# A change to a kernel

A Trainium2 kernel in Tile. Each change is traced through the code before it is run; then its result is given, and at the end why.

## The inputs

From the reference program:

~~~python
D_MODEL = 1024
BATCH = 1
SEQ = 256
DEPTH = 2
N_A_LAYERS = (DEPTH + 1) // 2
N_B_LAYERS = DEPTH - N_A_LAYERS
HEAD_DIM = 64
MEM_HEADS = 4
MEM_WIDTH = MEM_HEADS * HEAD_DIM
PRIMARY_WIDTH = D_MODEL - MEM_WIDTH
B_HEADS = PRIMARY_WIDTH // HEAD_DIM
CONV_CH = PRIMARY_WIDTH
CONV_WIDTH = 31
D_FF = 256 * ((8 * D_MODEL // 3 + 255) // 256)
MOBA_BLOCK = 256
MOBA_TOPK = 3
Q_CHUNK = 16
ROPE_THETA = 500000.0
ROPE_DIM = HEAD_DIM // 4
EPS = 1e-6
kernel_name = 'conformer_conv_moba_yoco_hybrid'
_drawn_inputs = setup_inputs
def setup_inputs(seed: int = 0) -> dict:
    key = jax.random.key(seed)
    it = iter(jax.random.split(key, 64))
    def w(shape, fan_in):
        return jax.random.normal(next(it), shape, jnp.float32) * fan_in ** -0.5
    def gain(shape):
        return 1.0 + 0.01 * jax.random.normal(next(it), shape, jnp.float32)
    def bias(shape):
        return 0.01 * jax.random.normal(next(it), shape, jnp.float32)
    x = jax.random.normal(next(it), (BATCH, SEQ, D_MODEL), jnp.float32)
    mem = jax.random.normal(next(it), (BATCH, 256, D_MODEL), jnp.float32)
    offsets = jax.random.randint(next(it), (BATCH, 1), 0, 8192, dtype=jnp.int32)
    positions = (offsets + jnp.arange(SEQ, dtype=jnp.int32)[None, :]).astype(jnp.int32)
    return {
        'x': x, 'mem': mem, 'positions': positions,
        'ffn1_norm_g': gain((DEPTH, D_MODEL)),
        'ffn1_w_gate': w((DEPTH, D_MODEL, D_FF), D_MODEL),
        'ffn1_w_up': w((DEPTH, D_MODEL, D_FF), D_MODEL),
        'ffn1_w_down': w((DEPTH, D_FF, D_MODEL), D_FF),
        'mix_norm_g': gain((DEPTH, D_MODEL)),
        'mem_norm_g': gain((DEPTH, D_MODEL)),
        'w_mem_kv': w((DEPTH, D_MODEL, 2 * MEM_WIDTH), D_MODEL),
        'mem_q_norm_g': gain((DEPTH, HEAD_DIM)),
        'mem_k_norm_g': gain((DEPTH, HEAD_DIM)),
        'w_o': w((DEPTH, PRIMARY_WIDTH + MEM_WIDTH, D_MODEL), PRIMARY_WIDTH + MEM_WIDTH),
        'ffn2_norm_g': gain((DEPTH, D_MODEL)),
        'ffn2_w_gate': w((DEPTH, D_MODEL, D_FF), D_MODEL),
        'ffn2_w_up': w((DEPTH, D_MODEL, D_FF), D_MODEL),
        'ffn2_w_down': w((DEPTH, D_FF, D_MODEL), D_FF),
        'a_w_in': w((N_A_LAYERS, D_MODEL, 2 * CONV_CH + MEM_WIDTH), D_MODEL),
        'a_dw_kernel': w((N_A_LAYERS, CONV_WIDTH, 1, CONV_CH), CONV_WIDTH),
        'a_dw_bias': bias((N_A_LAYERS, CONV_CH)),
        'a_ln_g': gain((N_A_LAYERS, CONV_CH)),
        'a_ln_b': bias((N_A_LAYERS, CONV_CH)),
        'kv_norm_g': gain((D_MODEL,)),
        'w_kv': w((D_MODEL, 2 * PRIMARY_WIDTH), D_MODEL),
        'k_norm_g': gain((HEAD_DIM,)),
        'b_w_in': w((N_B_LAYERS, D_MODEL, PRIMARY_WIDTH + MEM_WIDTH), D_MODEL),
        'b_q_norm_g': gain((N_B_LAYERS, HEAD_DIM)),
    }
def setup_inputs(seed=0):
    import zlib
    import numpy as np
    out = dict(_drawn_inputs(seed))
    spreads = {}
    factors = {'ffn1_norm_g': 8.0,
     'mix_norm_g': 8.0,
     'mem_norm_g': 8.0,
     'mem_q_norm_g': 8.0,
     'mem_k_norm_g': 8.0,
     'ffn2_norm_g': 8.0,
     'a_dw_bias': 35.936,
     'a_ln_g': 64.0,
     'a_ln_b': 64.0,
     'kv_norm_g': 34.272,
     'k_norm_g': 35.813,
     'b_q_norm_g': 38.359}
    for name, (base, spread) in spreads.items():
        noise = np.random.default_rng([zlib.crc32(name.encode()), seed]).standard_normal(out[name].shape)
        drawn = base * np.exp(spread * noise) if base else spread * noise
        out[name] = __import__('jax').numpy.asarray(drawn.astype(out[name].dtype))
    for name, factor in factors.items():
        out[name] = (out[name] * factor).astype(out[name].dtype)
    return out
~~~

## The kernel

This version passes the check below. Parts that the changes do not touch are left out, as marked.

~~~python
from contextlib import ExitStack
import numpy as np
import concourse.bass as bass
import concourse.tile as tile
from concourse import mybir
from concourse._compat import with_exitstack
F32 = mybir.dt.float32
F32R = mybir.dt.float32r
BF16 = mybir.dt.bfloat16
I32 = mybir.dt.int32
AF = mybir.ActivationFunctionType
ALU = mybir.AluOpType
AX = mybir.AxisListType
P = 128
DM = 1024
KD = DM // P
SEQ = 256
# ... lines 18 to 20 left out
HD = 64
MEM_HEADS = 4
MW = MEM_HEADS * HD
# ... lines 24 to 31 left out
EPS = 1e-6
SCALE = HD ** -0.5
CH = 2048
HC = 1024
# ... lines 36 to 84 left out
V_FFN1, V_MIX, V_MEM, V_FFN2, V_KV = 0, 16, 32, 48, 64
# ... lines 86 to 98 left out
def tile_kernel(ctx: ExitStack, tc: tile.TileContext, w, xT, memT, pos, vec, hg, const, wave, bias, taps, out):
    nc = tc.nc
    cp = ctx.enter_context(tc.tile_pool(name="cp", bufs=1))
    wp = ctx.enter_context(tc.tile_pool(name="wp", bufs=3))
    yp = ctx.enter_context(tc.tile_pool(name="yp", bufs=2))
    tp = ctx.enter_context(tc.tile_pool(name="tp", bufs=2))
    ps = ctx.enter_context(tc.tile_pool(name="ps", bufs=2, space=bass.MemoryType.PSUM))
    cst = cp.tile([P, NCONST], F32, name="cst")
    vt = cp.tile([P, NV], F32, name="vt")
    gt = cp.tile([P, NG * HD], F32, name="gt")
    pt = cp.tile([P, NT], I32, name="pt")
    x = cp.tile([P, KD, SEQ], F32, name="x")
    mT = cp.tile([P, KD, SEQ], F32, name="mT", tag="t8k")
    ident = cst[:, C_ID:C_ID + P]
    busy = cp.tile([P, 512], BF16, name="busy")
    nc.vector.memset(busy, 1.0)
    pw = ps.tile([P, 512], F32, name="pw", tag="sc", bufs=2)
    for i in range(WARM):
# ... lines 117 to 122 stand in the diff
    q = HC // 2
    for tiles, cols in ((slice(0, 1), slice(0, q)), (slice(1, 2), slice(q, HC)), (slice(2, 4), slice(HC, CH)),
                        (slice(4, KD), None)):
        nc.sync.dma_start(x[:, tiles], xT[:, tiles])
        if cols is not None:
            nc.sync.dma_start(raw0[:, cols], w[0][:, cols])
    nc.scalar.activation(warm, onec, AF.Silu)
    mhalf = cp.tile([P, 16], F32, name="mhalf")
    nc.vector.memset(mhalf, -0.5)
    state = {"chunk": 0, "half": 0, "raw": None, "order": "", "last": {}, "between": None, "made": [], "low_at": 0}
    def behind(i, other):
        tc.add_manual_dep(i.ins, other.ins.name,
                          mybir.DependencyInfo(mybir.DependencyClass.NoSync, mybir.DependencyReason.DATA),
                          reason="issue order")
    def in_order(engine, i):
        last = state["last"].get(engine)
        if engine in state["order"] and last is not None:
            behind(i, last)
        state["last"][engine] = i
# ... lines 142 to 148 left out
    def tables(func):
        behind(A(nc.scalar.activation(warm, onec, func)), state["func"])
    def mmul(*a, **k):
        return in_order("P", nc.tensor.matmul(*a, **k))
    def transp(*a, **k):
        i = in_order("P", nc.tensor.transpose(*a, **k))
        if state["between"] is not None:
            behind(i, state["between"])
            state["between"] = i
    def load_chunk(n):
        if n == 0:
            return raw0
        raw = wp.tile([P, CH], F32, name=f"raw{n}", tag="raw", bufs=3)
# ... lines 162 to 167 left out
    def half_hi():
# ... lines 169 to 172 left out
        wh = wp.tile([P, HC], F32R, name=f"wh{n}_{h}", tag="wh", bufs=4)
        wl = wp.tile([P, HC + P], F32R, name=f"wl{n}_{h}", tag="wl", bufs=4)[:, state["low_at"]:state["low_at"] + HC]
        state["chunk"], state["half"] = (n, 1) if h == 0 else (n + 1, 0)
        q = HC // 2 if n < 2 else HC
        parts = [slice(c, c + q) for c in range(0, HC, q)]
        def hi(s):
            state["act"] = nc.scalar.activation(wh[:, s], raw[:, s], AF.Copy)
            return state["act"]
        def lo(s):
            state["dve"] = nc.vector.tensor_tensor(wl[:, s], raw[:, s], wh[:, s].bitcast(F32), op=ALU.subtract)
            return state["dve"]
        return wh, wl, parts, hi, lo
    def half_chunk():
        if state["made"]:
            return state["made"].pop(0)
        wh, wl, parts, hi, lo = half_hi()
        for s in parts:
# ... lines 190 to 197 left out
    def mm3(o, wt, y, k, first, last, **kw):
        h, l = wt
        i = mmul(o, h, y[:, k, 0], start=first, stop=False, **kw)
        mmul(o, h, y[:, k, 1], start=False, stop=False, **kw)
        mmul(o, l, y[:, k, 0], start=False, stop=last, **kw)
        return i
    def mm2(o, wt, y, k, first, last, turn=None):
        h, l = wt
        a = mmul(o, h, y[:, k].rearrange("p a s -> p (a s)"), start=first, stop=False)
        if turn is not None:
            state["between"] = a
            turn()
            last_turn, state["between"] = state["between"], None
        b = mmul(o[:, :SEQ], l, y[:, k, 0], start=False, stop=last)
        if turn is not None:
            behind(b, last_turn)
# ... lines 214 to 216 left out
    def mm_group2(o, y, turns):
        for k, wt in enumerate(tiles_of(1)):
            mm2(o, wt, y, k, k == 0, k == KD - 1, turns.get(k))
    def both_halves(name, o, tag):
        c = tp.tile([P, SEQ], F32, name=name + "c", tag="cvq")
        nc.scalar.activation(c, o[:, SEQ:], AF.Copy)
        a = tp.tile([P, SEQ], F32, name=name, tag=tag)
        nc.vector.tensor_tensor(a, o[:, :SEQ], c, op=ALU.add)
        return a
    def mm3_tok(o, wh, wl, y, t, k, c, first, last):
        s = slice(t * P, (t + 1) * P)
        mmul(o, y[:, k, 0, s], wh[:, c], start=first, stop=False)
        mmul(o, y[:, k, 0, s], wl[:, c], start=False, stop=False)
        mmul(o, y[:, k, 1, s], wh[:, c], start=False, stop=last)
    def psum(name, tag="mm", bufs=4):
        return ps.tile([P, 512], F32, name=name, tag=tag, bufs=bufs)
# ... lines 233 to 236 left out
    def scaled_split(y, src, k, g, on_dve=False):
        yh, yl = y[:, :, 0], y[:, :, 1]
        if on_dve:
            h = nc.vector.tensor_scalar(yh[:, k], src, vt[:, g + k:g + k + 1], None, op0=ALU.mult)
        else:
            h = nc.scalar.activation(yh[:, k], src, AF.Copy, scale=vt[:, g + k:g + k + 1])
        return h, nc.vector.scalar_tensor_tensor(yl[:, k], src, vt[:, g + k:g + k + 1], yh[:, k].bitcast(F32),
                                                 op0=ALU.mult, op1=ALU.subtract)
    def square_sum(name, acc, src, first, adder=nc.gpsimd):
        if first:
            nc.scalar.activation(acc, src, AF.Square)
        else:
            sq = tp.tile([P, SEQ], F32, name=name, tag="sq")
            nc.scalar.activation(sq, src, AF.Square)
            adder.tensor_tensor(acc, acc, sq, op=ALU.add)
    def mean_cols(name, acc):
        pr = psum(name + "p", "aux", 2)
        for i in range(NT):
            mmul(pr[:, i:i + 1], acc[:, i * P:(i + 1) * P], onec, start=True, stop=True)
        v = tp.tile([P, NT], F32, name=name + "v", tag="rv")
        nc.vector.tensor_scalar(v, pr[:, :NT], EPS, None, op0=ALU.add)
        state["stat"] = state["last"]["P"]
        return v
    def rstd_cols(name, acc):
        v = mean_cols(name, acc)
        r = tp.tile([P, NT], F32, name=name, tag="rc", bufs=3)
        nc.gpsimd.tensor_tensor(r, v, mhalf[:, :NT], op=ALU.pow)
        return r
    def query_eps(name, v):
        e = cp.tile([P, NT], F32, name=name, tag="qe")
        nc.vector.tensor_scalar(e, v, HD * EPS, None, op0=ALU.mult)
        return e
    def bcast_rows(name, r):
        pb = psum(name + "p", "aux", 2)
        for i in range(NT):
            transp(pb[:, i * P:(i + 1) * P], r[:, i:i + 1].to_broadcast([P, P]), ident)
        state["rows"] = state["last"]["P"]
        rb = tp.tile([P, SEQ], F32, name=name, tag="rb")
        nc.vector.tensor_copy(rb, pb[:, :SEQ])
        return rb
    def new_acc(name):
        return tp.tile([P, SEQ], F32, name=name, tag="acc")
    def ffn(name, y, acc, nexts, store=False, hook=None, after=None, hook_down=None, r=None, plan=None):
        state["low_at"] = LOW_AT
        plan = plan or {}
        rows_at = [j for (j, _, _), what in plan.items() if what == "rows"]
        n = KF * 2 * SEQ
        hs = cp.tile([P, n + P], F32R, name=name + "hs", tag="hs")
        hs = hs[:, GATED_AT:GATED_AT + n].rearrange("p (k h s) -> p k h s", k=KF, h=2)
# ... lines 286 to 298 stand in the diff
            s = tp.tile([P, SEQ], F32, name=f"{name}s{j}", tag="s")
            state["func"] = nc.scalar.activation(s, g, AF.Silu)
            if store:
                nc.gpsimd.tensor_tensor(s, s, rb, op=ALU.mult)
            if callable(h):
                h = h()
            nc.vector.tensor_tensor(h, h, s, op=ALU.mult)
            nc.scalar.activation(hs[:, j, 0], h, AF.Copy)
            nc.vector.tensor_tensor(hs[:, j, 1], h, hs[:, j, 0].bitcast(F32), op=ALU.subtract)
        for j in range(KF):
            if hook and j > 1:
                with tc.issue_after(state["act"].ins), tc.issue_after(state["dve"].ins), \
                        tc.issue_after(state["sync"].ins):
                    hook(j)
            if first and j == 0:
                four = [psum(f"{name}{'gu'[i % 2]}{i // 2}") for i in range(4)]
                it = tiles_of(4)
                state["order"] = "P"
                for k in range(KD):
                    wts = [next(it) for _ in four]
                    for o, (wh, _) in zip(four, wts):
                        mmul(o, wh, y[:, k].rearrange("p a s -> p (a s)"), start=k == 0, stop=False)
                    for at in range(2):
                        for i in range(KEEP.get((k, at), 0)):
                            mmul(pw, busy[:, :P], busy, start=True, stop=True)
                        if at == 0:
                            for o, (_, wl) in zip(four, wts):
                                mmul(o[:, :SEQ], wl, y[:, k, 0], start=False, stop=k == KD - 1)
                state["order"] = ""
                acc = new_acc(name + "acc0")
                behind(nc.scalar.dma_start(cst, const), state["act"])
                sq = cp.tile([P, KD, SEQ], F32, name="sq0", tag="kv")
                for k in range(KD):
                    nc.scalar.activation(sq[:, k], x[:, k], AF.Square)
                n = KD
                while n > 1:
                    n //= 2
                    add = nc.vector.tensor_tensor(acc if n == 1 else sq[:, :n].rearrange("p k s -> p (k s)"),
                                                  sq[:, :n].rearrange("p k s -> p (k s)"),
                                                  sq[:, n:2 * n].rearrange("p k s -> p (k s)"), op=ALU.add)
                    if n == KD // 2:
                        behind(add, state["dve"])
            if first and j < 2:
                pg, pu = four[2 * j:2 * j + 2]
            else:
                at = ("sc", 2) if first and j == 2 else ()
                pg, pu = psum(f"{name}g{j}", *at), psum(f"{name}u{j}", *at)
                if j == 0:
                    wts = [list(tiles_of(1)) for _ in range(2)]
                    for ks in (range(KD - 1), (KD - 1,)):
                        for o, wt in zip((pg, pu), wts):
                            for k in ks:
                                mm2(o, wt[k], y, k, k == 0, k == KD - 1)
# ... lines 352 to 359 stand in the diff
                    halves[j] = both_halves(f"{name}gs{j}", pg, "g"), both_halves(f"{name}h{j}", pu, "h")
                continue
            if rb is None:
                rb = norm["rb"]
            halves[j] = pg, pu
            for i in sorted(halves):
                g, h = halves.pop(i)
                if i > 1 or not rows_at:
                    g, h = both_halves(f"{name}gs{i}", g, "g"), (lambda i=i, h=h: both_halves(f"{name}h{i}", h, "h"))
                gated(i, g, h, rb)
        if after:
            tables(after)
        ys = [y_tiles(f"{name}y{i}", Y_AT.get(f"{name}y{i}", 16)) for i in range(len(nexts))]
        acc = new_acc(name + "acc")
        it = tiles_of(KD * KF // 8)
        for m in range(KD):
            po = psum(f"{name}o{m}")
# ... lines 377 to 379 left out
            both_sums = m < KD - 1 or not store
# ... lines 381 to 385 left out
            if store:
                d = both_halves(f"{name}d{m}", po, "g") if both_sums else po[:, :SEQ]
                nc.vector.scalar_tensor_tensor(x[:, m], d, 0.5, x[:, m], op0=ALU.mult, op1=ALU.add)
# ... lines 389 to 391 left out
            nc.vector.scalar_tensor_tensor(d, d, 0.5, rb, op0=ALU.mult, op1=ALU.mult)
            nc.vector.tensor_tensor(x[:, m], d, x[:, m], op=ALU.add)
            for yy, g in zip(ys, nexts):
                state["ends"] = scaled_split(yy, x[:, m], m, g)
            square_sum(f"{name}q{m}", acc, x[:, m], m == 0, nc.vector if m == KD - 1 else nc.gpsimd)
        state["low_at"] = 0
        return ys, acc
    def heads_norm(name, t, n):
        sq = tp.tile([P, MW], F32, name=name + "q", tag="sq")
        nc.scalar.activation(sq[:, :n * HD], t, AF.Square)
        ms = tp.tile([P, 4], F32, name=name + "m", tag="ms")
        nc.vector.tensor_reduce(ms[:, :n], sq[:, :n * HD].rearrange("p (h d) -> p h d", d=HD), axis=AX.X, op=ALU.add)
        return ms
    def rope(name, q, cos, sin, a=None, b=None, on=lambda i: i):
        n, h = q.shape[1:3]
        if a is None:
            a = tp.tile([P, n, h, ROT], F32, name=name + "a", tag="ra")
            b = tp.tile([P, n, h, ROT], F32, name=name + "b", tag="rbb")
        def heads(table):
            return table[:, :, None, :].to_broadcast([P, n, h, table.shape[2]])
        on(nc.vector.tensor_tensor(a, q[:, :, :, :ROT], heads(cos), op=ALU.mult))
        on(nc.vector.tensor_tensor(b[:, :, :, :HALF], q[:, :, :, HALF:ROT], heads(sin[:, :, :HALF]), op=ALU.mult))
        on(nc.vector.tensor_tensor(b[:, :, :, HALF:], q[:, :, :, :HALF], heads(sin[:, :, HALF:]), op=ALU.mult))
        on(nc.vector.tensor_tensor(q[:, :, :, :ROT], a, b, op=ALU.add))
    def gain_b(g, n):
        return gt[:, None, g * HD:(g + 1) * HD].to_broadcast([P, n, HD])
    def to_heads_T(name, src, dst, pair0, t, tag="aux", scale=1.0):
        pp = psum(name, tag, 2)
        for i in range(2):
            transp(pp[:, i * P:(i + 1) * P], src[:, i * P:(i + 1) * P], ident)
        nc.scalar.activation(dst[:, pair0:pair0 + 2, t * P:(t + 1) * P],
                             pp[:, :2 * P].rearrange("p (a b) -> p a b", a=2), AF.Copy, scale=scale)
    def proj(name, y, *uses):
        os_ = [psum(f"{name}{t}") for t in range(NT)]
# ... lines 426 to 438 left out
    def keys(name, r, g, dst, pair0, rot, defer=None, gq=None):
        scale = 1.0 if gq is None else vt[:, V_QG + gq:V_QG + gq + 1]
        def use(t, o):
            tt = tp.tile([P, MW], F32, name=f"{name}t{t}", tag="tok")
            nc.scalar.activation(tt, o, AF.Copy, scale=r[:, t:t + 1])
            ms = heads_norm(f"{name}s{t}", tt, 4)
            v = tp.tile([P, 4], F32, name=f"{name}v{t}", tag="hv")
            nc.vector.tensor_scalar(v, ms, 1.0 / HD, EPS, op0=ALU.mult, op1=ALU.add)
            rk = tp.tile([P, 4], F32, name=f"{name}r{t}", tag="hr")
            nc.gpsimd.tensor_tensor(rk, v, mhalf[:, :4], op=ALU.pow)
            t3 = tt.rearrange("p (h d) -> p h d", d=HD)
            nc.vector.tensor_tensor(t3, t3, rk[:, :, None].to_broadcast([P, 4, HD]), op=ALU.mult)
            nc.gpsimd.tensor_tensor(t3, t3, gain_b(g, 4), op=ALU.mult)
# ... lines 452 to 455 left out
            if defer is None:
# ... lines 457 to 460 left out
    def values(name, r, dst, col0):
        def use(t, o):
            nc.scalar.activation(dst[:, t, col0:col0 + MW], o, AF.Copy, scale=r[:, t:t + 1])
        return use
# ... lines 465 to 476 left out
    def stepper():
        steps = {}
        def step(name):
            def add(f):
                assert name not in steps, name
                steps[name] = f
            return add
        return steps, step
    def heads_pair(step, place, pr, pTs, cat, name, qT, kT, v, pair, causal, kc, s_tag, o_tag):
# ... lines 486 to 489 left out
        nb, sm, rs = ([place(NT) for _ in range(2)] for _ in range(3))
# ... lines 491 to 555 left out
        def _():
            o = at["o"] = psum(f"{name}o", *o_tag)
            for e in range(2):
                mmul(o[hs[e], :SEQ], v[:, 0, vc[e]], pTs[e][:, :SEQ], start=True, stop=False)
            for e in range(2):
                if causal:
                    mmul(o[hs[e], P:SEQ], v[:, 1, vc[e]], pTs[e][:, SEQ:SEQ + P], start=False, stop=True)
                else:
                    mmul(o[hs[e], :SEQ], v[:, 1, vc[e]], pTs[e][:, SEQ:], start=False, stop=True)
        @step(f"{name}.hi")
        def _():
            A(nc.scalar.activation(cat()[:, kc, 0], at["o"][:, :SEQ], AF.Copy))
        @step(f"{name}.lo")
        def _():
            V(nc.vector.tensor_tensor(cat()[:, kc, 1], at["o"][:, :SEQ], cat()[:, kc, 0].bitcast(F32),
                                      op=ALU.subtract))
# ... lines 572 to 576 left out
    def mem_kv(layer, y, rm):
        kT = cp.tile([P, 2, SEQ], F32, name=f"mk{layer}", tag="mk")
        v = cp.tile([P, NT, MW], F32, name=f"mv{layer}", tag="mv")
        proj(f"mkv{layer}", y, keys(f"mk{layer}", rm, G_MK + layer, kT, 0, False, None, 2), values(f"mv{layer}", rm, v, 0))
        return kT, v
    def out_sums(name):
        o = []
        for m in range(0, KD, 2):
            po = psum(f"{name}o{m}")
            o += [po[:, :SEQ], po[:, SEQ:]]
            yield o
    def out_first(i, m):
        if m % 2:
            behind(i, state["first"])
        else:
            state["first"] = i
    def out_end(m, o, ys, acc, g, name):
        nc.vector.tensor_tensor(x[:, m], o[m], x[:, m], op=ALU.add)
        scaled_split(ys, x[:, m], m, g)
        square_sum(f"{name}q{m}", acc, x[:, m], m == 0)
    y = y_tiles("y0")
    for k in range(KD):
        scaled_split(y, x[:, k], k, V_FFN1, k % 2 == 0)
    kv0 = []
    def prepare(j):
# ... lines 602 to 609 left out
        if j == 14:
            posf = cp.tile([P, NT], F32, name="posf")
            nc.vector.tensor_copy(posf, pt)
            ang = cp.tile([P, NT, HALF], F32, name="ang")
            for i in range(NT):
                nc.vector.tensor_scalar(ang[:, i], cst[:, C_FREQ:C_FREQ + HALF], posf[:, i:i + 1], None, op0=ALU.mult)
            for shift, dst in ((0.25, cosT), (0.0, sinT)):
                kk = tp.tile([P, NT, HALF], F32, name="kk", tag="kk")
                nc.vector.tensor_scalar(kk, ang, 1.0 / TWO_PI, shift, op0=ALU.mult, op1=ALU.add)
                nc.vector.tensor_scalar(kk, kk, ROUND, ROUND, op0=ALU.add, op1=ALU.subtract)
                rr = tp.tile([P, NT, HALF], F32, name="rr", tag="rr")
                nc.vector.scalar_tensor_tensor(rr, kk, -PI_1, ang, op0=ALU.mult, op1=ALU.add)
                nc.vector.scalar_tensor_tensor(rr, kk, -PI_2, rr, op0=ALU.mult, op1=ALU.add)
                nc.vector.scalar_tensor_tensor(rr, kk, -PI_3, rr, op0=ALU.mult, op1=ALU.add)
                if shift:
                    nc.vector.tensor_scalar(rr, rr, TWO_PI / 4, None, op0=ALU.add)
# ... lines 626 to 629 left out
                else:
                    nc.vector.tensor_scalar(dst[:, :, :HALF], dst[:, :, HALF:], -1.0, None, op0=ALU.mult)
            g = gt[:, G_Q * HD:G_Q * HD + ROT]
            nc.vector.tensor_tensor(cosQ, cosT, g[:, None].to_broadcast([P, NT, ROT]), op=ALU.mult)
            for to, fr in ((slice(0, HALF), slice(HALF, ROT)), (slice(HALF, ROT), slice(0, HALF))):
                nc.vector.tensor_tensor(sinQ[:, :, to], sinT[:, :, to], g[:, None, fr].to_broadcast([P, NT, HALF]),
                                        op=ALU.mult)
# ... lines 637 to 647 left out
        macc = tp.tile([P, SEQ], F32, name="macc", tag="macc", bufs=1)
        for k in range(KD):
            square_sum(f"mq{k}", macc, mT[:, k], k == 0)
        nc.vector.tensor_scalar(vt[:, V_QG:], vt[:, V_QG:], -1.0, None, op0=ALU.mult)
        for r in (0, HD):
            nc.vector.memset(vt[r:r + ROT, V_QG + 1:V_QG + 2], -1.0)
        nc.vector.tensor_copy(rm, rstd_cols("rm_", macc))
    identb = cp.tile([P, P], BF16, name="identb")
    maskb = cp.tile([P, P], BF16, name="maskb")
    cosT = cp.tile([P, NT, ROT], F32, name="cosT")
    sinT = cp.tile([P, NT, ROT], F32, name="sinT")
    cosQ = cp.tile([P, NT, ROT], F32, name="cosQ")
    sinQ = cp.tile([P, NT, ROT], F32, name="sinQ")
    rm = cp.tile([P, NT], F32, name="rm")
    spec = cp.tile([P, NSPEC], F32, name="spec", tag="kv")
    roots = cp.tile([3 * REACH, 2 * P], F32, name="roots")
    tapw = cp.tile([3 * REACH, PW], F32, name="tapw")
    kv1t = cp.tile([P, 4 * SEQ], F32, name="kv1t")
    kv1 = (kv1t[:, :2 * SEQ].rearrange("p (a s) -> p a s", a=2),
           kv1t[:, 2 * SEQ:].rearrange("p (t c) -> p t c", t=NT))
    def spectra():
        rootr = cp.tile([3 * REACH, 2 * P], F32R, name="rootr")
        tapr = cp.tile([3 * REACH, PW], F32R, name="tapr")
        nc.scalar.activation(rootr, roots, AF.Copy)
        nc.scalar.activation(tapr, tapw, AF.Copy)
        low = slice(2 * REACH, 3 * REACH)
        nc.vector.tensor_tensor(tapr[low], tapw[low], tapr[low].bitcast(F32), op=ALU.subtract)
        for i in range(3):
            o = psum(f"spc{i}", "aux", 2)
            for at in range(512 * i, 512 * (i + 1), MW):
                which, c = at // PW, at % PW
                mmul(o[:, at % 512:at % 512 + MW], rootr[:, which * P:(which + 1) * P], tapr[:, c:c + MW],
                     start=True, stop=True)
            nc.scalar.activation(spec[:, 512 * i:512 * (i + 1)], o, AF.Copy)
    my1 = []
    def next_mem(m):
        if m == 0:
# ... lines 685 to 691 stand in the diff
    h3 = flat.rearrange("p (b c) -> p b c", b=3)
    zs = [[place(3, MW) for _ in range(2)] for _ in range(2)]
    cv = place(NT, PW)
    prs = [[place(2 * SEQ) for _ in range(2)] for _ in range(2)]
    pTs = [place(2 * SEQ) for _ in range(2)]
    qk, sq0 = place(NT, 4, HD), place(NT, 4, HD)
    pTs1 = [piece.rearrange("p t h d -> p (t h d)") for piece in (qk, sq0)]
    qms, qc = place(NT, 4), place(NT, 4)
    bn, agg = place(NT, 3, 6), place(NT, 2)
    ev, ee, rc, var, rl = (place(NT) for _ in range(5))
    qT = cp.tile([P, 2, SEQ], F32, name="q0T", tag="q0T")
    kT, v = kv0
    halves, pss, late = {}, {}, {}
    def cat():
# ... lines 706 to 708 left out
    for i in range(HEAD1):
        @step(f"hi{i}")
        def _(i=i):
# ... lines 712 to 714 left out
            if i == HEAD0 + 1:
                behind(j, state["ends"][0])
        @step(f"lo{i}")
        def _(i=i):
            for s in halves[i][2]:
                j = V(halves[i][4](s))
            if i == HEAD0:
                behind(j, state["ends"][1])
# ... lines 723 to 726 left out
    def _():
        pss["cn"] = psum("cnp", "aux", 2)
        for t in range(NT):
            mmul(pss["cn"][:, t:t + 1], acc[:, t * P:(t + 1) * P], onec, start=True, stop=True)
    @step("cv")
    def _():
        V(nc.vector.tensor_scalar(ev, pss["cn"][:, :NT], EPS, None, op0=ALU.add))
    @step("ce")
    def _():
        V(nc.vector.tensor_scalar(ee, ev, HD * EPS, None, op0=ALU.mult))
    @step("cr")
    def _():
        G(nc.gpsimd.tensor_tensor(rc, ev, mhalf[:, :NT], op=ALU.pow))
    def project(name, yy, first, ks, n):
        per = HC // n
        if ks[0] == 0:
            pss[name] = [psum(f"{name}{t}") for t in range(NT)]
        for k in ks:
            wh, wl = halves[first + k // per][:2]
# ... lines 746 to 748 left out
    def gated_group(name, g, first):
# ... lines 750 to 753 left out
        for i in range(4):
            ks = (2 * i, 2 * i + 1)
            if g == 0 and i == 3:
                for k in ks:
                    step(f"{name}.{i}{'ab'[k % 2]}")(lambda k=k: project(name, y, first, (k,), 2 * MW))
            else:
                step(f"{name}.{i}")(lambda ks=ks: project(name, y, first, ks, 2 * MW))
        for t in range(NT):
            @step(f"{name}.s{t}")
            def _(t=t):
                sg[t] = tp.tile([P, MW], F32, name=f"{name}s{t}", tag="s")
                state["func"] = A(nc.scalar.activation(sg[t], pss[name][t][:, MW:], AF.Sigmoid, scale=rc[:, t:t + 1]))
            @step(f"{name}.h{t}")
            def _(t=t):
                V(nc.vector.scalar_tensor_tensor(h3[:, t, gs], pss[name][t][:, :MW], rc[:, t:t + 1], sg[t],
                                                 op0=ALU.mult, op1=ALU.mult))
# ... lines 770 to 775 left out
        def wide(what, r, n):
            return spec[r, what + g * MW:what + (g + 1) * MW][:, None].to_broadcast([r.stop - r.start, n, MW])
        whole, low, high = slice(0, P), slice(0, BINS), slice(BINS, P)
        for b, (bs, n) in ranges.items():
            @step(f"{name}.F{b}")
            def _(b=b, bs=bs, n=n):
                pss[name + "X" + b] = psum(f"{name}X{b}", "sc", 2)
                mmul(out_of("X", b, n), spec[:, S_F:S_F + P], h3[:, bs, gs], start=True, stop=True)
            @step(f"{name}.z{b}")
            def _(b=b, bs=bs, n=n):
                X = out_of("X", b, n)
                V(nc.vector.tensor_tensor(z1[:, bs], X, wide(S_A, whole, n), op=ALU.mult))
                V(nc.vector.tensor_tensor(z2[high, bs], X[low], wide(S_B, low, n), op=ALU.mult))
                V(nc.vector.tensor_tensor(z2[low, bs], X[high], wide(S_B, high, n), op=ALU.mult))
            @step(f"{name}.y{b}")
            def _(bs=bs):
                G(nc.gpsimd.tensor_tensor(z1[:, bs], z1[:, bs], z2[:, bs], op=ALU.add))
            @step(f"{name}.I{b}")
            def _(b=b, bs=bs, n=n):
                pss[name + "O" + b] = psum(f"{name}O{b}", "aux", 2)
                mmul(out_of("O", b, n), spec[:, S_G:S_G + P], z1[:, bs], start=True, stop=True)
        @step(f"{name}.e02")
        def _():
            V(nc.vector.tensor_tensor(cv[:, :, gs], out_of("O", "02", 2), wide(S_BIAS, whole, 2), op=ALU.add))
        @step(f"{name}.e1")
        def _():
            for t, fr in ((0, 2), (1, 0)):
                r = slice(fr * REACH, (fr + 1) * REACH)
                V(nc.vector.tensor_tensor(cv[:REACH, t, gs], pss[name + "O1"][r, :MW],
                                          spec[r, S_BIAS + g * MW:S_BIAS + (g + 1) * MW], op=ALU.add))
# ... lines 806 to 809 left out
    for g, (name, first) in enumerate((("A", 0), ("B", 4), ("C", 10))):
        gated_group(name, g, first)
    for i in range(2):
        @step(f"Q.{i}")
        def _(i=i):
            if i == 0:
                pss["Q"] = psum("Q")
# ... lines 817 to 828 left out
    def _():
        V(nc.vector.tensor_reduce(qms.rearrange("p t h -> p (t h)"), sq0.rearrange("p t h d -> p (t h) d"), axis=AX.X,
                                  op=ALU.add))
        V(nc.vector.tensor_tensor(qms, qms, ee[:, :, None].to_broadcast([P, NT, 4]), op=ALU.add))
    @step("q.p")
    def _():
        G(nc.gpsimd.tensor_tensor(qc.rearrange("p t h -> p (t h)"), qms.rearrange("p t h -> p (t h)"), mhalf[:, :8],
                                  op=ALU.pow))
    @step("q.m")
    def _():
        for t in range(NT):
            V(nc.vector.tensor_tensor(qk[:, t], pss["Q"][:, t * MW:(t + 1) * MW].rearrange("p (h d) -> p h d", d=HD),
                                      qc[:, t, :, None].to_broadcast([P, 4, HD]), op=ALU.mult))
    @step("q.T")
    def _():
        pss["qT"] = psum("qT", "aux", 2)
# ... lines 845 to 849 left out
    def _():
        A(nc.scalar.activation(qT.rearrange("p a s -> p (a s)"), pss["qT"], AF.Copy))
# ... lines 852 to 857 left out
    for t in range(NT):
        @step(f"K.t{t}")
        def _(t=t):
            tok[t] = tp.tile([P, MW], F32, name=f"mk1t{t}", tag="tok")
            A(nc.scalar.activation(tok[t], pss["M"][t][:, :MW], AF.Copy, scale=rm[:, t:t + 1]))
        @step(f"K.v{t}")
        def _(t=t):
            A(nc.scalar.activation(kv1[1][:, t], pss["M"][t][:, MW:], AF.Copy, scale=rm[:, t:t + 1]))
        @step(f"K.s{t}")
        def _(t=t):
            hv[t] = tp.tile([P, MW], F32, name=f"mk1q{t}", tag="sq")
            A(nc.scalar.activation(hv[t], tok[t], AF.Square))
        @step(f"K.r{t}")
        def _(t=t):
            ms = tp.tile([P, 4], F32, name=f"mk1m{t}", tag="ms")
            V(nc.vector.tensor_reduce(ms, hv[t].rearrange("p (h d) -> p h d", d=HD), axis=AX.X, op=ALU.add))
            hv[t] = tp.tile([P, 4], F32, name=f"mk1v{t}", tag="hv")
            V(nc.vector.tensor_scalar(hv[t], ms, 1.0 / HD, EPS, op0=ALU.mult, op1=ALU.add))
        @step(f"K.p{t}")
        def _(t=t):
            rk = tp.tile([P, 4], F32, name=f"mk1r{t}", tag="hr")
            G(nc.gpsimd.tensor_tensor(rk, hv[t], mhalf[:, :4], op=ALU.pow))
            hv[t] = rk
        @step(f"K.m{t}")
        def _(t=t):
            t3 = tok[t].rearrange("p (h d) -> p h d", d=HD)
            V(nc.vector.tensor_tensor(t3, t3, hv[t][:, :, None].to_broadcast([P, 4, HD]), op=ALU.mult))
        @step(f"K.g{t}")
        def _(t=t):
            t3 = tok[t].rearrange("p (h d) -> p h d", d=HD)
            G(nc.gpsimd.tensor_tensor(t3, t3, gain_b(G_MK + 1, 4), op=ALU.mult))
    @step("K.T")
    def _():
        pss["KT"] = psum("mk1p", "aux", 2)
# ... lines 892 to 895 left out
    def _():
        A(nc.scalar.activation(kv1t[:, :2 * SEQ], pss["KT"], AF.Copy, scale=vt[:, V_QG:V_QG + 1]))
# ... lines 898 to 904 left out
    def _():
        for t in range(NT):
            V(nc.vector.bn_aggr(agg[:, t], bn[:, t].rearrange("p g s -> p (g s)")))
        V(nc.vector.tensor_scalar(var, agg[:, :, 1], EPS, None, op0=ALU.add))
    @step("L.r")
    def _():
        G(nc.gpsimd.tensor_tensor(rl, var, mhalf[:, :NT], op=ALU.pow))
    for t in range(NT):
        @step(f"L.z{t}")
        def _(t=t):
            V(nc.vector.tensor_scalar(cv[:, t], cv[:, t], agg[:, t, 0:1], rl[:, t:t + 1], op0=ALU.subtract,
                                      op1=ALU.mult))
    for i in range(CC // 2):
        @step(f"L.T{i}")
        def _(i=i):
            pss["L", i] = psum(f"lt{i}", *(("sc", 2) if i % 2 else ("aux", 2)))
# ... lines 921 to 924 left out
    for c in range(CC):
# ... lines 926 to 931 left out
        def _(c=c):
            A(nc.scalar.activation(cat()[:, c, 0], flat[:, c * SEQ:(c + 1) * SEQ], AF.Copy))
        @step(f"c{c}.l")
        def _(c=c):
            V(nc.vector.tensor_tensor(cat()[:, c, 1], flat[:, c * SEQ:(c + 1) * SEQ], cat()[:, c, 0].bitcast(F32),
                                      op=ALU.subtract))
    def rows(i, k):
# ... lines 939 to 945 left out
            if opens:
                out_first(j, m)
    for i, k in enumerate((CC, CC + 1, 0, 1, 2)):
        step(f"o.{k}")(lambda i=i, k=k: rows(18 + i, k))
    state["order"] = "PVAG"
    for name in MIX0:
        steps[name]()
    state["order"] = ""
    o, cat = late["o"], late["cat"]
    ys = y_tiles("oay")
    acc = new_acc("oaacc")
    it = tiles_of(CC - FIRST_CAT)
    for m in range(KD):
        for k in range(FIRST_CAT, CC):
            mm3(o[m], next(it), cat, k, False, k == CC - 1, skip_group_check=True)
        out_end(m, o, ys, acc, V_FFN2, "oa")
    y = ys
    (ykv, y), acc = ffn("b", y, acc, (V_KV, V_FFN1 + KD), plan={(2, "g", 5): "rows"})
    kvs = cp.tile([P, 2 * NPAIR * SEQ], F32, name="kvs", tag="kv")
    kTs = kvs[:, :NPAIR * SEQ].rearrange("p (a s) -> p a s", a=NPAIR)
    vs = kvs[:, NPAIR * SEQ:].rearrange("p (t c) -> p t c", t=NT)
    rkv = rstd_cols("rkv", acc)
    turns = []
    kuse = [keys(f"sk{i}", rkv, G_K, kTs, 2 * i, True, turns if i == 2 else None, 1) for i in range(3)]
    vuse = [values(f"sv{i}", rkv, vs, i * MW) for i in range(3)]
    proj("kv0", ykv, kuse[0], kuse[1])
    proj("kv1", ykv, kuse[2], vuse[0])
    proj("kv2", ykv, vuse[1], vuse[2])
    (y,), acc = ffn("c", y, acc, (V_MIX + KD,), after=AF.Exp, r=rkv,
                    plan={(2 + i, "g", 4): turn for i, turn in enumerate(turns)})
    qT = cp.tile([P, KD, SEQ], F32, name="q1T", tag="t8k")
    cat = y_tiles("cat1")
    ys = y_tiles("oby")
    place = room_of(cp.tile([P, KF * 2 * SEQ], F32, name="room", tag="hs"))
    steps, step = stepper()
    halves = {}
    for i in range(20):
        @step(f"hi{i}")
        def _(i=i):
# ... lines 985 to 989 left out
            if i == 4:
                behind(j, state["ends"][0])
# ... lines 992 to 994 left out
        def _(i=i):
            for s in halves[i][2]:
                j = V(halves[i][4](s))
            if i == 3:
                behind(j, state["ends"][1])
    eps = place(NT)
    @step("rq")
    def _():
        steps["rq_sum"] = psum("rqp", "aux", 2)
        for t in range(NT):
            mmul(steps["rq_sum"][:, t:t + 1], acc[:, t * P:(t + 1) * P], onec, start=True, stop=True)
    @step("re")
    def _():
        V(nc.vector.tensor_scalar(eps, steps["rq_sum"][:, :NT], EPS, HD * EPS, op0=ALU.add, op1=ALU.mult))
    def queries1(name, u, pair0, rot):
        q = place(NT, 4, HD)
        sq, ms, c = place(NT, 4, HD), place(NT, 4), place(NT, 4)
        at = {}
        if not rot:
            state["free"] = [piece.rearrange("p t h d -> p (t h d)") for piece in (q, sq)]
        def product(half, t):
            wh, wl = halves[2 * u + half][:2]
            o = at["o"][:, t * MW:(t + 1) * MW]
            for i in range(KD // 2):
                k = half * KD // 2 + i
                s, cols = slice(t * P, (t + 1) * P), slice(i * MW, (i + 1) * MW)
                j = mmul(o, y[:, k, 0, s], wh[:, cols], start=k == 0 and t == 0, stop=False, skip_group_check=True)
                if k == 0 and t == 0:
                    at["first"] = j
                elif k == 0:
                    behind(j, at["first"])
                mmul(o, y[:, k, 0, s], wl[:, cols], start=False, stop=False, skip_group_check=True)
                mmul(o, y[:, k, 1, s], wh[:, cols], start=False, stop=k == KD - 1, skip_group_check=True)
        @step(f"{name}.a")
        def _():
            at["o"] = psum(f"{name}J")
            for t in range(NT):
                product(0, t)
        for t in range(NT):
# ... lines 1034 to 1038 left out
            @step(f"{name}.sq{t}")
            def _(t=t):
                A(nc.scalar.activation(sq[:, t], o3(t), AF.Square))
            @step(f"{name}.rd{t}")
            def _(t=t):
                V(nc.vector.tensor_reduce(ms[:, t], sq[:, t], axis=AX.X, op=ALU.add))
                V(nc.vector.tensor_scalar(ms[:, t], ms[:, t], eps[:, t:t + 1], None, op0=ALU.add))
            @step(f"{name}.pw{t}")
            def _(t=t):
                G(nc.gpsimd.tensor_tensor(c[:, t], ms[:, t], mhalf[:, :4], op=ALU.pow))
            @step(f"{name}.sc{t}")
            def _(t=t):
                V(nc.vector.tensor_tensor(q[:, t], o3(t), c[:, t, :, None].to_broadcast([P, 4, HD]), op=ALU.mult))
# ... lines 1052 to 1057 left out
        def _():
            at["T"] = psum(f"{name}T", "aux", 2)
# ... lines 1060 to 1064 left out
        def _():
            A(nc.scalar.activation(qT[:, pair0:pair0 + 2].rearrange("p a s -> p (a s)"), at["T"], AF.Copy))
# ... lines 1067 to 1069 left out
    def _():
        A(nc.scalar.activation(warm, onec, AF.Silu))
# ... lines 1072 to 1074 left out
    def output(mp):
        at = {}
        def product(h, i):
            wh, wl = halves[8 + 4 * h + mp][:2]
            for j, k in enumerate(OUT_KS[4 * h:4 * h + 4]):
                s = slice((i * 4 + j) * P, (i * 4 + j + 1) * P)
                opens = h == 0 and j == 0
                first = mm3(at["o"][:, i * SEQ:(i + 1) * SEQ], (wh[:, s], wl[:, s]), cat, k, opens and i == 0,
                            h == 1 and j == 3, skip_group_check=True)
                if opens and i == 0:
                    at["first"] = first
                elif opens:
                    behind(first, at["first"])
        @step(f"x{mp}.0")
        def _():
            at["o"] = psum(f"obo{mp}")
            for i in range(2):
                product(0, i)
        for i in range(2):
# ... lines 1094 to 1098 left out
            def _(m=m, i=i):
                V(nc.vector.tensor_tensor(x[:, m], at["o"][:, i * SEQ:(i + 1) * SEQ], x[:, m], op=ALU.add))
            gm = vt[:, V_FFN2 + KD + m:V_FFN2 + KD + m + 1]
            @step(f"e{m}.h")
            def _(m=m, gm=gm):
                A(nc.scalar.activation(ys[:, m, 0], x[:, m], AF.Copy, scale=gm))
            @step(f"e{m}.l")
            def _(m=m, gm=gm):
                V(nc.vector.scalar_tensor_tensor(ys[:, m, 1], x[:, m], gm, ys[:, m, 0].bitcast(F32), op0=ALU.mult,
                                                 op1=ALU.subtract))
# ... lines 1109 to 1112 left out
            def _(m=m):
                seen.append(m)
                if len(seen) > 1:
                    G(nc.gpsimd.tensor_tensor(sums, squares[:, seen[0]] if len(seen) == 2 else sums, squares[:, m],
                                              op=ALU.add))
    kT, v = kv1
    for u, name in enumerate(("mq", "b0", "b1", "b2")):
        queries1(name, u, NPAIR if u == 0 else 2 * (u - 1), u > 0)
    for i in range(2):
        heads_pair(step, place, prs[i], state["free"] if i else pTs, lambda: cat, f"m{i}", qT[:, NPAIR:], kT, v, i, False, CC + i,
                   ("mm", 4) if i else ("sc", 2), ())
    for i in range(NPAIR):
        heads_pair(step, place, prs[i % 2], state["free"] if i % 2 else pTs, lambda: cat, f"a{i}", qT, kTs, vs, i, True, i,
                   ("mm", 4) if i % 2 else ("sc", 2), ("aux", 2) if i >= NPAIR - 2 else ())
    for mp in range(KD // 2):
        output(mp)
    state["order"] = "PVAG"
    for name in MIX1:
        steps[name]()
    state["order"] = ""
    y, acc = ys, sums
    ffn("d", y, acc, (), store=True, plan={(2, "g", 4): "rows"})
    assert state["chunk"] * CH * P == w.shape[0] * CH * P, state
def _pack_weights(np_, d):
    parts = []
    def a_tiles(m, ks, ncol):
        return m.reshape(ks, P, ncol, P).transpose(1, 2, 0, 3)
    def chunks(t):
        t = t.reshape(P, -1, CH)
        parts.append(t.transpose(1, 0, 2))
    def pair(m0, m1, n):
        a, b = a_tiles(m0, KD, n), a_tiles(m1, KD, n)
        chunks(np_.stack([a, b], axis=2))
    def blocks(m, n):
        return m.reshape(KD, P, m.shape[1] // n, n).transpose(1, 2, 0, 3)
    def cols(m, n=NB):
        chunks(blocks(m, n))
    def out_w(m, early=0):
# ... lines 1151 to 1157 left out
    def ffn_kv(which, layer, memory):
        pair(d[f"{which}_w_gate"][layer], d[f"{which}_w_up"][layer], KF)
        if memory:
            up = parts.pop()
            cols(d["w_mem_kv"][layer])
            kv = parts.pop()
            parts.append(np_.concatenate([up[:MEM_AT], kv, up[MEM_AT:]], axis=0))
        chunks(a_tiles(d[f"{which}_w_down"][layer], KF, KD))
    ffn_kv("ffn1", 0, True)
    head = parts[0][:2].reshape(2, P, 2, KD, P).transpose(1, 3, 0, 2, 4).reshape(P, 2, CH)
    parts[0] = np_.concatenate([head.transpose(1, 0, 2), parts[0][2:]], axis=0)
# ... lines 1169 to 1185 left out
    return np_.ascontiguousarray(np_.concatenate(parts, axis=0))
def _pack_vectors(np_, d):
    def c(v):
        return v.reshape(-1, P).T
    parts = []
    for n in ("ffn1_norm_g", "mix_norm_g", "mem_norm_g", "ffn2_norm_g"):
        parts += [c(d[n][0]), c(d[n][1])]
    parts.append(c(d["kv_norm_g"]))
    parts += [c(d["a_ln_g"][0]), c(d["a_ln_b"][0])]
    parts.append(np_.tile(np_.stack([d["mem_q_norm_g"][1], d["b_q_norm_g"][0], d["mem_q_norm_g"][0]], axis=1), (2, 1)))
    return np_.ascontiguousarray(np_.concatenate(parts, axis=1))
# ... lines 1197 to 1203 left out
def _waves(np_):
# ... lines 1205 to 1215 left out
    first = np_.concatenate([one, re, ny, re], axis=1)
    other = np_.concatenate([zero, im, zero, -im], axis=1)
    roots = np_.concatenate([first, other], axis=1)
# ... lines 1219 to 1228 left out
def kernel(**inputs):
    import concourse.bacc as bacc
    from concourse.bass_utils import run_bass_kernel_spmd
    d = {k: np.asarray(v) for k, v in inputs.items()}
# ... lines 1233 to 1248 left out
    args = [nc.dram_tensor(f"in_{n}", a.shape, mybir.dt.from_np(a.dtype), kind="ExternalInput").ap()
            for n, a in arrays.items()]
# ... lines 1251 to 1253 left out
    r = run_bass_kernel_spmd(nc, [{f"in_{n}": a for n, a in arrays.items()}], core_ids=[0])
    got = r.results[0]["out"]
    return np.ascontiguousarray(got.reshape(DM, SEQ).T)[None]
~~~

## The check

Each version is built for the chip and then run in the instruction-level simulator with its race detector on. The run must end, and the outputs must be finite and agree with the reference within bounds. A version can fail by a data race, a semaphore race, a deadlock, NaN or inf, wrong values, a read of memory that it has not written, or a refusal by the build. The simulator fills memory that was never written with NaN and refuses most reads of bytes that still belong to an earlier tile. Tile gives a tile its slot at its first write; tiles of one tag take their slots in the order in which the code first writes them, while other ready work may be reordered; a deadlock over slots is found when the kernel is built.

## Change 1, to the kernel above

~~~diff
--- before.py
+++ after.py
@@ -117,6 +117,8 @@
         nc.tensor.matmul(pw, busy[:, :P], busy, start=True, stop=True)
     onec = cp.tile([P, 1], F32, name="onec")
     nc.vector.memset(onec, 1.0 / DM)
+    onef = cp.tile([P, P], F32R, name="onef")
+    nc.gpsimd.tensor_copy(onef, onec.to_broadcast([P, P]))
     warm = cp.tile([P, 1], F32, name="warm")
     nc.scalar.dma_start(vt[:, :V_LG], vec[:, :V_LG])
     raw0 = wp.tile([P, CH], F32, name="raw0", tag="raw", bufs=3)
@@ -286,13 +288,24 @@
         first = acc is None
         rb = None if r is None else bcast_rows(name + "nb", r)
         halves = {}
-        norm = {"r": r}
-        def mean():
-            norm["r"] = rstd_cols(name + "nr", acc)
+        norm = {}
+        def parts():
+            a = tp.tile([P, 2, SEQ], F32R, name=name + "ap", tag="ap", bufs=1)
+            nc.scalar.activation(a[:, 0], acc, AF.Copy)
+            nc.vector.tensor_tensor(a[:, 1], acc, a[:, 0].bitcast(F32), op=ALU.subtract)
+            norm["parts"] = a
         def rows():
-            norm["rb"] = bcast_rows(name + "nb", norm["r"])
+            pb = psum(name + "nbp", "aux", 2)
+            for i in range(2):
+                j = mmul(pb[:, :SEQ], onef, norm["parts"][:, i], start=i == 0, stop=i == 1)
+                if state["between"] is not None:
+                    behind(j, state["between"])
+                    state["between"] = j
+            state["rows"] = state["last"]["P"]
+            norm["rb"] = tp.tile([P, SEQ], F32, name=name + "nb", tag="rb")
+            nc.vector.tensor_scalar(norm["rb"], pb[:, :SEQ], EPS, -0.5, op0=ALU.add, op1=ALU.mult)
         def planned(j, which):
-            return {k: {"mean": mean, "rows": rows}.get(what, what) for (jj, w_, k), what in plan.items()
+            return {k: rows if what == "rows" else what for (jj, w_, k), what in plan.items()
                     if (jj, w_) == (j, which)}
         def gated(j, g, h, rb):
             nc.vector.tensor_tensor(g, g, rb, op=ALU.mult)
@@ -352,8 +365,8 @@
                 else:
                     mm_group2(pg, y, planned(j, "g"))
                     mm_group2(pu, y, planned(j, "u"))
-            if j == 0 and "mean" not in plan.values() and r is None:
-                mean()
+            if j == (1 if first else 0) and r is None:
+                parts()
             if rb is None and j < rows_at[0]:
                 halves[j] = pg, pu
                 if j < 2:
@@ -685,7 +698,7 @@
             my1.append(y_tiles("my1", 0))
         scaled_split(my1[0], mT[:, m], m, V_MEM + KD)
     (y,), acc = ffn("a", y, None, (V_MIX,), hook=prepare, after=AF.Sigmoid, hook_down=next_mem,
-                    plan={(2, "u", 1): "mean", (3, "g", 3): "rows"})
+                    plan={(3, "g", 3): "rows"})
     place = room_of(cp.tile([P, KF * 2 * SEQ], F32, name="hc", tag="hs"))
     steps, step = stepper()
     flat = place(3 * PW)
~~~

### Trace

1. Hunks in order.
 - Setup: new `onef` [128,128] F32R in `cp` (512 B per partition), filled by a gpsimd copy of `onec` broadcast.
 - `ffn`: `mean` (an "aux" bank, `mean_cols`, pow) is dropped. `parts` writes `a` [P,2,SEQ] F32R, tag "ap", one slot of 2048 B. `rows` now makes two matmuls into `pb[:, :SEQ]` (tag "aux", 2 bufs) and one `tensor_scalar` into tag "rb". `planned` maps "rows" only.
 - Call site: `parts()` runs after j==1 for the first FFN, else after j==0.
 - Layer "a" plan: the "mean" entry is removed, (3,"g",3) "rows" is kept.

2. `onef`. Its source is `onec`, memset to 1/1024 before the copy and never rewritten in printed code. Both lie in SBUF, so GpSimd may touch them. The value is a power of two, so F32R rounding loses nothing. The free-dimension broadcast has step 0 within a partition, which keeps partitions in dim 0. The first reader is `rows`, and the tile dependency orders it.

3. Does `acc` exist when `parts` runs? In "a", `first` is true and `acc = new_acc(...)` is made in the j==0 branch, with the tree of adds ending in `acc if n == 1`. `parts` runs at j==1, after that. In "b", `acc` comes from `out_end`'s `square_sum`; in "d" it is `sums`, made by the mixer steps. In "c", `r=rkv`, so `r is None` is false and `parts` is skipped; `rb` comes from `bcast_rows`. All four calls have a writer.

4. Is "parts" always before "rows"? For "a" the keys are parts at j=1, rows at (3,"g",3). For "b" they are parts at j=0, rows at (2,"g",5). For "d" they are parts at j=0, rows at (2,"g",4). `norm["parts"]` is set each time. For "a", j=0,1,2 satisfy `j < rows_at[0]` = 3 and are held in `halves`; at j=3 `rb = norm["rb"]` exists. "ap" is first written in the order a, b, d, and each earlier tile's last reader is a matmul long before the next write, so one slot suffices.

5. The matmuls. `onef` is [K=128, M=128], and the moving operand `a[:, i]` is [128,256] F32R: output 256 fp32 = 1024 B, inside one bank. i=0 has start=True, i=1 start=False, stop=True; no other group uses that "aux" bank meanwhile, since live tiles do not share one. The bits are cleared then set on all four quadrants, and the second adds. `a[:,0]` is the rounded `acc`, `a[:,1]` the remainder, so every output row is sum(acc)/1024, the mean square over 1024 channels.

6. Issue edges. `mm2` sets `state["between"] = a`, `rows` puts j behind it and moves `between` to j, twice; `b` goes behind the second. This is a forward chain on TensorE. The inputs need ScalarE and VectorE work that does not depend on `b`, so no cycle. PSUM pressure falls by one "aux" tile per FFN. The VectorE read of `pb` takes one PSUM input and is ordered after the stop matmul.

7. Removed block. `state["stat"]` was set through `mean_cols`; no reader of it is printed. `rm_` in `prepare` and `rkv` still set it, and nothing further can be read from the shown lines. The space total cannot be formed; growth is 2560 B, with no visible limit crossed.

8. The replacement arithmetic. Before: `nc.gpsimd.tensor_tensor(r, v, mhalf[:, :NT], op=ALU.pow)` gave (mean square + EPS)^-0.5. Now: `nc.vector.tensor_scalar(norm["rb"], pb[:, :SEQ], EPS, -0.5, op0=ALU.add, op1=ALU.mult)` gives -(mean square + EPS)/2. Does another line take the root? `gated` multiplies g by `rb`; the down path multiplies by 0.5 and `rb`; `store` multiplies s by `rb`. None takes a root. The scale is therefore negative and grows with the mean square.

9. Is the result finite but wrong, or does it overflow? Magnitudes by layer:
 - "a": x rms about 1, gain about 8, rb about -0.5. g about 4 rms, h about 8, product about 23, update about 23·0.5·0.5 = 6. Finite, x about 6.
 - Mixer 0: `rc` still uses pow, so it is normalised. The conv branch carries `a_ln_g` about 64, and w_o keeps scale, so x is about 40.
 - "b": mean square about 1600, rb about -800. g raw about 320, times 800 is 2.6e5; silu rms about 1.8e5; times h 320 is 6e7; times 0.5·800 gives x about 2e10.
 - "c": uses `rkv` from `rstd_cols`, a true reciprocal root; its update is moderate and x stays about 2e10. Mixer 1 is likewise normalised, with squares near 1e23, within fp32.
 - "d": mean square about 5e20, rb about -2.5e20. g about 8·2e10·2.5e20 = 4e31, still finite. Silu on the positive side returns about 4e31. Then `if store: nc.gpsimd.tensor_tensor(s, s, rb, op=ALU.mult)` gives about 1e52, beyond fp32's 3.4e38.

10. How robust is that estimate? With X the rms entering "d", s·rb is about 2·X^5, which overflows for X above about 2e7. X is about 2.8·x^6 for x entering "b", so x near 14 suffices, and a gain of 64 puts it in the tens. Thirteen decades of margin remain. The inf then meets `h`, `hs[:, j, 0]` becomes inf, and `hs[:, j, 1]` is inf minus inf, NaN. Each output column contracts over all of `hs`, so the NaN reaches `x` and the store.

11. Weighing. Races, slots and operand legality close in steps 2 to 6; a possible unseen reader of `stat` and the space total leave a small build risk. The wrong exponent operation is certain on every schedule. Finite wrong values arise in "a" and "b", but the last FFN is expected to overflow, so the output should hold NaN or inf before any comparison of values. Forecast: non-finite values, with plain wrong values the runner-up.

Verdict before the run: it produces NaN or inf (chance of passing: 2 in 100).

### Result

The version produced NaN or inf.

~~~text
NonfiniteError: ds0_8240 has 16276 nonfinite elements, 49.67041015625%
~~~

## Trying a fix

Step 8 found the fault: `rows` ends in `op1=ALU.mult` with -0.5, so no root is taken. Steps 9 and 10 follow that scale to the NaN or inf counted as 16276 nonfinite elements, 49.67041015625%, in `ds0_8240`. The repair must supply the power -0.5.

~~~diff
--- before.py
+++ after.py
@@ -304,5 +304,6 @@
             state["rows"] = state["last"]["P"]
             norm["rb"] = tp.tile([P, SEQ], F32, name=name + "nb", tag="rb")
-            nc.vector.tensor_scalar(norm["rb"], pb[:, :SEQ], EPS, -0.5, op0=ALU.add, op1=ALU.mult)
+            nc.vector.tensor_scalar(norm["rb"], pb[:, :SEQ], EPS, None, op0=ALU.add)
+            nc.gpsimd.tensor_tensor(norm["rb"], norm["rb"], mhalf[:, :1].to_broadcast([P, SEQ]), op=ALU.pow)
         def planned(j, which):
             return {k: rows if what == "rows" else what for (jj, w_, k), what in plan.items()
~~~

VectorE reads PSUM and adds EPS; GpSimd then raises the SBUF tile to -0.5, as `rstd_cols` does, so `rb` is again the reciprocal root in every row. The in-place form and the broadcast of one column are both used elsewhere. No tile or byte is added. GpSimd gets 256 elements of pow per partition in three FFNs, ordered by tile dependencies. The remaining risk is a value error that the nonfinite output hid; a pass is expected. Chance of passing: 91 in 100.

The patched version passed the check.

The run confirms that restoring the power -0.5 makes the output finite and within the bounds; the patched version was not run on a chip. The patch cures the fault. It keeps `onef`, `parts` and the two matmuls, and gives up only the single closing instruction on VectorE: a pow over 256 columns on GpSimd follows the add. No printed line shows another place to mend.

## Why change 1 failed

`gated`, the down path and the `store` branch only multiply by `rb`, so the root has to be taken before `rb` reaches them. Before the change, `rstd_cols` took it with `op=ALU.pow` against `mhalf`, and `bcast_rows` only copied the result. The deciding rule is the arithmetic in the code, which would spoil a chip run as well (not run).

The trace in hindsight. The forecast was right, and steps 8 to 10 decided it: the lost power, then the overflow in "d" at `s` times `rb`.

Step 10: "overflows for X above about 2e7" is false; 2·X^5 reaches 3.4e38 at about 4.4e7. Step 10: "X is about 2.8·x^6" is false; step 9's own factors give 5.7·x^6, or 2.3e10 at x = 40. The limit near 14 still holds.

Step 6: "one "aux" tile per FFN" is false for "c", where neither version computes a mean.

The x of about 40 after mixer 0 was an estimate over partly unprinted lines. The failing run showed that the build passes, which step 11 left as a small doubt, and the patched version passed the whole check.

To carry over. When a normalisation is restructured, evaluate the new scale for a sample mean square and look for the reciprocal root, here lost when `op=ALU.pow` with -0.5 became `op1=ALU.mult` with -0.5. If it is gone, carry magnitudes through every layer to tell wrong values from overflow.
